# A change to a kernel

A Trainium2 kernel in raw Bass for eight cores. Each change is traced through the code before it is run; then its result is given, and at the end why.

## The inputs

From the reference program:

~~~python
D_MODEL = 1024
BATCH = 8
SEQ = 2048
DEPTH = 4
DEC_BATCH = 128
DEC_SEQ = 4
PAST_LEN = 16384
PAGE_SIZE = 128
EPS = 1e-6
N_A = (DEPTH + 1) // 2
N_B = DEPTH // 2
CHUNK = 128
D_V = 2 * D_MODEL
H_A = 8
HD_A = D_V // H_A
POOL_WINDOWS = (2, 4, 8, 16)
N_POOL_GROUPS = len(POOL_WINDOWS)
GD_B = D_MODEL // N_POOL_GROUPS
POOL_BUF = max(POOL_WINDOWS) - 1
D_FF = 2816
CONV_W = 3
kernel_name = "hybrid_gmlp_pool_convffn_step"
def setup_inputs(seed: int = 0) -> dict:
    key = jax.random.key(seed)
    ks = jax.random.split(key, 20)
    f32 = jnp.float32
    nrm = lambda k, shape, s: jax.random.normal(k, shape, f32) * s
    return {
        "x_prompt": nrm(ks[0], (BATCH, SEQ, D_MODEL), 1.0),
        "x_sample": nrm(ks[1], (DEC_BATCH, DEC_SEQ, D_MODEL), 1.0),
        "state_pool": nrm(ks[2], (N_B, DEC_BATCH, POOL_BUF, D_MODEL), 1.0),
        "state_ffn_conv": nrm(ks[3], (DEPTH, DEC_BATCH, CONV_W - 1, D_FF), 0.5),
        "norm_mix": 1.0 + nrm(ks[4], (DEPTH, D_MODEL), 0.05),
        "norm_ffn": 1.0 + nrm(ks[5], (DEPTH, D_MODEL), 0.05),
        "norm_final": 1.0 + nrm(ks[6], (D_MODEL,), 0.05),
        "w_in_a": nrm(ks[7], (N_A, D_MODEL, 2 * D_V), D_MODEL ** -0.5),
        "g_v_a": 1.0 + nrm(ks[8], (N_A, D_V), 0.05),
        "w_s_a": nrm(ks[9], (N_A, H_A, CHUNK, CHUNK), CHUNK ** -0.5),
        "b_s_a": 1.0 + nrm(ks[10], (N_A, H_A, CHUNK), 0.05),
        "w_out_a": nrm(ks[11], (N_A, D_V, D_MODEL), D_V ** -0.5),
        "w_pool_b": nrm(ks[12], (N_B, N_POOL_GROUPS, GD_B, GD_B), GD_B ** -0.5),
        "scale_b": 1.0 + nrm(ks[13], (N_B, D_MODEL), 0.1),
        "w_gate": nrm(ks[14], (DEPTH, D_MODEL, D_FF), D_MODEL ** -0.5),
        "w_val": nrm(ks[15], (DEPTH, D_MODEL, D_FF), D_MODEL ** -0.5),
        "conv_w": nrm(ks[16], (DEPTH, CONV_W, D_FF), CONV_W ** -0.5),
        "conv_b": nrm(ks[17], (DEPTH, D_FF), 0.01),
        "w_down": nrm(ks[18], (DEPTH, D_FF, D_MODEL), D_FF ** -0.5),
    }
~~~

## The kernel

This version passes the check below. Parts that the changes do not touch are left out, as marked.

~~~python
import numpy as np
from contextlib import ExitStack
import concourse.bass as bass
import concourse.mybir as mybir
from concourse.bass_utils import run_bass_kernel_spmd
F32 = mybir.dt.float32
BF16 = mybir.dt.bfloat16
I32 = mybir.dt.int32
AF = mybir.ActivationFunctionType
ALU = mybir.AluOpType
N_CORES = 8
D = 1024
DFF = 2816
DV = 2048
DEPTH = 4
SEQ = 2048
NSEQ = 16
NG = 2
NP = 1024
NS = 32
NT = NP + NS
TB = [0, 384, 768, 1056]
TW = [384, 384, 288]
TT = 384
KC = 8
FC = 22
# ... lines 27 to 35 left out
        self.reads = []
# ... lines 37 to 51 left out
class Eng:
# ... lines 53 to 68 left out
    def op(self, fn, reads=(), writes=(), dsem=None):
        best = {}
        def add(t, raw):
            k = t.sem.name
            if k not in best:
                best[k] = [t, raw]
            else:
                if best[k][0].val < t.val:
                    best[k][0] = t
                best[k][1] = best[k][1] or raw
        for r in reads:
            for o in r.overl:
                if o.last_write is not None:
                    add(o.last_write, True)
                if r.space == "ps":
                    for t in o.reads:
                        add(t, False)
        for w in writes:
            for o in w.overl:
                if o.last_write is not None:
                    add(o.last_write, False)
                for t in o.reads:
                    add(t, False)
# ... lines 92 to 95 left out
        ins = fn(self.h)
        self.nops += 1
        if dsem is not None:
            dsem.count += 16
            ins.then_inc(dsem.sem, 16)
            tick = Tick(dsem.sem, dsem.count, dict(self.know))
        else:
            self.count += 1
            ins.then_inc(self.sem, 1)
# ... lines 105 to 118 left out
def tiles_of(c0, c1):
    return [t for t in range(3) if TB[t] < c1 and c0 < TB[t + 1]]
def build_program():
# ... lines 122 to 156 left out
    with es:
# ... lines 158 to 167 left out
        def alloc(name, shape, dt, off=None, pieces=None):
            b = Buf()
            nb = int(np.prod(shape[1:])) * esz(dt)
            if off is None:
                off = cursor[0]
                cursor[0] = al(off + nb)
            assert off + nb <= base + ARENA_BYTES, (name, off + nb - base, ARENA_BYTES)
            b.t = nc.alloc_sbuf_tensor_at(name, list(shape), dt, offset=off)
            b.off, b.nb, b.end = off, nb, al(off + nb)
            b.r = {}
            if pieces is None:
                b.r[None] = Res(reg, "sb", off, off + nb, name)
            else:
                for key, lo, hi in pieces:
                    b.r[key] = Res(reg, "sb", off + lo * esz(dt), off + hi * esz(dt), f"{name}{key}")
            b.all = list(b.r.values())
            return b
        def virt(name, i):
            return Res(reg, "v_" + name, i, i + 1, f"{name}{i}")
        def grid(nrow):
            return [((k, tt), k * NT + TB[tt], k * NT + TB[tt + 1]) for k in range(nrow) for tt in range(3)]
        def slots(n, w):
            return [((i,), i * w, (i + 1) * w) for i in range(n)]
        xT = alloc("xT", [128, KC, NT], F32, pieces=grid(KC))
        ring = alloc("ring", [128, RING // 2], BF16, pieces=[])
# ... lines 193 to 195 left out
        onesb = alloc("onesb", [128, 128], BF16)
        epsb = alloc("epsb", [128, 1], F32)
        pvd = alloc("pvd", [128, KC, 12], F32)
        pvf = alloc("pvf", [128, FC, 16], F32, pieces=[((i,), i * 128, min((i + 1) * 128, FC * 16)) for i in range(3)])
        msmf = alloc("msmf", [32, 8, 32], F32)
        msmf.all = [virt("msmf", i) for i in range(8)]
        msmp = alloc("msmp", [32, 8, 32], BF16)
        brow = alloc("brow", [1, 2, 8, 32], BF16)
        brow.all = [virt("brow", i) for i in range(16)]
        browM = alloc("browM", [128, 2, 512], BF16)
        browM.all = [virt("browM", i) for i in range(16)]
        band = alloc("band", [128, 4, BANDW], BF16)
        zl = alloc("zl", [128, 2, D], BF16, pieces=slots(2, D))
        convhist = alloc("convhist", [128, DEPTH, FC, 2], F32,
                         pieces=[((l, f), (l * FC + f) * 2, (l * FC + f + 1) * 2) for l in range(DEPTH) for f in range(FC)])
        rstd = alloc("rstd", [128, NT], F32, pieces=[((tt,), TB[tt], TB[tt + 1]) for tt in range(3)])
        gfin = alloc("gfin", [128, D], F32, off=rstd.off)
        stg = alloc("stg", [128, 2, D], F32, pieces=slots(2, D))
        vstat = alloc("vstat", [128, 4, 4], F32, pieces=slots(4, 4))
        nwt = alloc("nwt", [128, 2], F32)
        ASb = alloc("ASb", [128, FC, 8, 6], F32, pieces=[((f,), f * 48, (f + 1) * 48) for f in range(FC)])
        cin = alloc("cin", [128, 3, 128], F32, pieces=slots(3, 128))
        cout = alloc("cout", [128, 3, 128], F32, pieces=slots(3, 128))
        junk = alloc("junk", [128, 1024], BF16)
        nws = alloc("nws", [128, 3, 4], F32, pieces=slots(3, 4))
        hst = alloc("hst", [128, 3, 4], F32, pieces=slots(3, 4))
        PH = cursor[0]
        hB = alloc("hB", [128, KC, NT], BF16, off=PH, pieces=grid(KC))
        UB = alloc("UB", [128, EC, NT], BF16, off=hB.end, pieces=grid(EC))
        gvb = alloc("gvb", [128, DV], F32, off=UB.end)
        wsf = alloc("wsf", [128, 8, 128], F32, off=gvb.end)
        wsp = alloc("wsp", [128, 2, 8 * 128], BF16, off=wsf.end, pieces=slots(2, 1024))
        vsb = alloc("vsb", [128, DV], F32, off=wsp.end, pieces=slots(2, 1024))
        vb = alloc("vb", [128, 2, DV], BF16, off=vsb.end, pieces=[((i, h), i * DV + h * 1024, i * DV + (h + 1) * 1024) for i in range(2) for h in range(2)])
        mT = alloc("mT", [128, FC, NT], BF16, off=hB.end, pieces=grid(FC))
        cb = alloc("cb", [128, 4, 384], F32, off=mT.end, pieces=slots(4, 384))
        cst = alloc("cst", [128, FC * 16], F32, off=mT.end)
        sqb = alloc("sqb", [128, 2, KC, 384], BF16, off=cb.end, pieces=[((i, k), (i * KC + k) * 384, (i * KC + k + 1) * 384) for i in range(2) for k in range(KC)])
        h47 = alloc("h47", [128, KC, 47], F32, off=sqb.end)
        pmB = alloc("pmB", [128, KC, NS], BF16, off=h47.end)
        sqx = alloc("sqx", [128, 2, 288], BF16, off=pmB.end, pieces=slots(2, 288))
        def sq_of(tt, kc):
            if tt == 2 and kc < 2:
                return sqx.t[:, kc, :], sqx.r[(kc,)]
            return sqb.t[:, tt % 2, kc, 0:TW[tt]], sqb.r[(tt % 2, kc)]
# ... lines 241 to 246 stand in the diff
        bank_r = [Res(reg, "ps", b * 2048, (b + 1) * 2048, f"bank{b}") for b in range(8)]
        def bank(b, c0=0, c1=512):
            return psum[:, b * 512 + c0: b * 512 + c1]
        def mksem(n):
            return es.enter_context(nc.semaphore(n))
        es.enter_context(nc.Block())
        PE = Eng("pe", nc.tensor, mksem("s_pe"), self_safe=True)
        ACT = Eng("act", nc.scalar, mksem("s_act"))
        DVE = Eng("dve", nc.vector, mksem("s_dve"))
        POOL = Eng("pool", nc.gpsimd, mksem("s_pool"))
        SP = Eng("sp", nc.sync, mksem("s_sp"))
        dsems = []
        def newdsem(n):
            d = DmaSem(mksem(n))
            dsems.append(d)
            return d
        NRS = 10
        ring_sem = [newdsem(f"d_ring{i}") for i in range(NRS)]
        ring_v = [virt("ringsem", i) for i in range(NRS)]
        stg_ld = [newdsem(f"d_stgl{i}") for i in range(2)]
        stg_st = [newdsem(f"d_stgs{i}") for i in range(2)]
        xs_ld = [newdsem(f"d_xs{i}") for i in range(3)]
# ... lines 269 to 298 left out
        def pe(cost, fn, reads, writes):
            PE.op(fn, reads=reads, writes=writes)
            vt[0] += cost
# ... lines 302 to 316 left out
        def hold():
            b = nb()
            held.add(b)
# ... lines 320 to 325 left out
        for g in range(NG):
            for l in range(DEPTH):
                j = l // 2
                if l % 2 == 0:
                    for u in range(4):
                        plan(("U", g, l, u), w_in_a[j], u * 512, 512, KC)
                    for u in range(4):
                        plan(("V", g, l, u), w_in_a[j], DV + u * 512, 512, KC)
                    for q in range(4):
                        plan(("O", g, l, q), w_out_a[j], q * 256, 256, EC)
                else:
                    plan(("P", g, l), w_pool_b[j], 0, 256, KC)
                for u in range(6):
                    cw = min(512, DFF - u * 512)
                    plan(("G", g, l, u), w_gate[l], u * 512, cw, KC)
                    plan(("A", g, l, u), w_val[l], u * 512, cw, KC)
                for dc in range(KC):
                    plan(("D", g, l, dc), w_down[l], dc * 128, 128, FC)
# ... lines 344 to 375 left out
        POOL.op(lambda e: e.memset(onesb.t[:], 1.0), writes=onesb.all)
# ... lines 377 to 382 left out
        def xs_of(g, c):
            return (xq, c - 3, xq_ld) if g == 0 and 3 <= c < 6 else (xs, c % 3, xs_ld)
        def load_x(g, c, held_for=()):
            n = 128 if c < 8 else NS
            src = x_prompt[g * NP + c * 128:g * NP + (c + 1) * 128, :] if c < 8 else x_sample[g * NS:(g + 1) * NS, :]
# ... lines 388 to 404 left out
        def tr_pvd(e):
            for kc in range(KC):
                i = e.transpose(bank(7, kc * 16, kc * 16 + 11), vecs[0:11, kc * 128:(kc + 1) * 128], ident.t[0:11, 0:11])
            return i
        def pvd_part():
            PE.op(tr_pvd, reads=vec_r + stg_guard + ident.all, writes=[bank_r[7]])
            DVE.op(lambda e: e.tensor_copy(out=pvd.t[:, :, 0:11], in_=bank(7, 0, 128).rearrange("p (k c) -> p k c", c=16)[:, :, 0:11]),
                   reads=[bank_r[7]], writes=pvd.all)
        DVE.op(lambda e: e.tensor_copy(out=identB.t[:], in_=ident.t[:]), reads=ident.all, writes=identB.all)
        def rsqrt(n, k):
            vr = [vstat.r[(k,)]]
            x, y, t = vstat.t[0:n, k, 2:3], vstat.t[0:n, k, 3:4], nwt.t[0:n, 0:1]
            DVE.op(lambda e: e.tensor_scalar(out=y.bitcast(I32), in0=x.bitcast(I32), scalar1=-0.5, scalar2=float(0x5F3759DF), op0=ALU.mult, op1=ALU.add), reads=vr, writes=vr)
            for it, c in enumerate((-3.0, -12.0, -768.0)):
                DVE.op(lambda e: e.scalar_tensor_tensor(out=t, in0=y, scalar=x, in1=y, op0=ALU.mult, op1=ALU.mult), reads=vr, writes=nwt.all)
                DVE.op(lambda e: e.scalar_tensor_tensor(out=y, in0=t, scalar=c, in1=y, op0=ALU.add, op1=ALU.mult), reads=vr + nwt.all, writes=vr)
            DVE.op(lambda e: e.tensor_scalar(out=y, in0=y, scalar1=-1.0 / 8192, scalar2=None, op0=ALU.mult), reads=vr, writes=vr)
            return y, vr
        sflip = [0]
        def row_stats(n, src, srcr, width):
# ... lines 425 to 428 left out
            DVE.op(lambda e: e.tensor_scalar(out=vstat.t[0:n, k, 2:3], in0=vstat.t[0:n, k, 0:1], scalar1=EPS, scalar2=None, op0=ALU.add),
                   reads=[vstat.r[(k,)]], writes=[vstat.r[(k,)]])
            return rsqrt(n, k)
        def span(c):
            return c * 128, (128 if c < 8 else NS)
        def x_src(g, c):
            return x_prompt[g * NP + c * 128:g * NP + (c + 1) * 128, :] if c < 8 else x_sample[g * NS:(g + 1) * NS, :]
        def newton(bf, w):
            x, t, y = (bf.t[:, i, 0:w] for i in range(3))
            xr, tr, yr = ([bf.r[(i,)]] for i in range(3))
            DVE.op(lambda e: e.tensor_scalar(out=y.bitcast(I32), in0=x.bitcast(I32), scalar1=-0.5, scalar2=float(0x5F3759DF), op0=ALU.mult, op1=ALU.add), reads=xr, writes=yr)
            for c in (-3.0, -12.0, -768.0):
                DVE.op(lambda e: e.tensor_tensor(out=t, in0=y, in1=y, op=ALU.mult), reads=yr, writes=tr)
                DVE.op(lambda e: e.tensor_tensor(out=t, in0=t, in1=x, op=ALU.mult), reads=tr + xr, writes=tr)
                DVE.op(lambda e: e.scalar_tensor_tensor(out=y, in0=t, scalar=c, in1=y, op0=ALU.add, op1=ALU.mult), reads=tr + yr, writes=yr)
            DVE.op(lambda e: e.tensor_scalar(out=y, in0=y, scalar1=-1.0 / 8192, scalar2=None, op0=ALU.mult), reads=yr, writes=yr)
        def h_stat(g, tt):
# ... lines 446 to 451 left out
            DVE.op(lambda e: e.tensor_scalar(out=hst.t[:, 0, 0:3], in0=hst.t[:, 0, 0:3], scalar1=EPS, scalar2=None, op0=ALU.add), reads=[hst.r[(0,)]], writes=[hst.r[(0,)]])
            newton(hst, 3)
            for i, c in enumerate(cs):
                n = span(c)[1]
                bf, k, _ = xs_of(g, c)
                DVE.op(lambda e: e.scalar_tensor_tensor(out=ht.t[0:n, i, :], in0=bf.t[0:n, k, :], scalar=hst.t[0:n, 2, i:i + 1], in1=gmix.t[0:n, :], op0=ALU.mult, op1=ALU.mult),
                       reads=[bf.r[(k,)], hst.r[(2,)]] + gmix.all, writes=[ht.r[(i,)]])
        def h_mm(g, c):
# ... lines 460 to 463 left out
            def f(e):
                for kc in range(KC):
# ... lines 466 to 469 left out
            ACT.op(lambda e: e.activation(out=hB.t[:, :, col0:col0 + n], in_=pv[:, :, 0:n], func=AF.Copy),
                   reads=[bank_r[b], bank_r[b + 1]], writes=[hB.r[(kc, tt)] for kc in range(KC)])
# ... lines 472 to 474 left out
        def x_path(g, c):
# ... lines 476 to 479 left out
            def f(e):
                for kc in range(KC):
                    i = e.transpose(pv[:, kc, 0:n], stg.t[0:n, k, kc * 128:(kc + 1) * 128], ident.t[0:n, 0:n])
                return i
            pe(1.7, f, [stg.r[(k,)]] + ident.all, [bank_r[b], bank_r[b + 1]])
            tt = tiles_of(col0, col0 + n)[0]
            ACT.op(lambda e: e.activation(out=xT.t[:, :, col0:col0 + n], in_=pv[:, :, 0:n], func=AF.Copy),
                   reads=[bank_r[b], bank_r[b + 1]], writes=[xT.r[(kc, tt)] for kc in range(KC)])
        def y_path(g, c, given=None):
            col0, n = span(c)
            tt = tiles_of(col0, col0 + n)[0]
            b = npair()
            pv = psum[0:n, b * 512:b * 512 + 1024]
            def f(e):
                for kc in range(KC):
                    i = e.transpose(pv[:, kc * 128:(kc + 1) * 128], xT.t[:, kc, col0:col0 + n], ident.t[:])
                return i
            pe(1.7, f, [xT.r[(kc, tt)] for kc in range(KC)] + ident.all, [bank_r[b], bank_r[b + 1]])
            rs, rr = given or row_stats(n, pv, [bank_r[b], bank_r[b + 1]], D)
            bf, si, sem = (xs, c % 3, y_st) if given else (stg, c % 2, stg_st)
            DVE.op(lambda e: e.scalar_tensor_tensor(out=bf.t[0:n, si, :], in0=pv, scalar=rs, in1=gfin.t[0:n, :], op0=ALU.mult, op1=ALU.mult),
                   reads=[bank_r[b], bank_r[b + 1]] + rr + gfin.all, writes=[bf.r[(si,)]])
            dst = y_prompt[g * NP + col0:g * NP + col0 + 128, :] if c < 8 else y_sample[g * NS:(g + 1) * NS, :]
            SP.op(lambda e: e.dma_start(out=dst, in_=bf.t[0:n, si, :]), reads=[bf.r[(si,)]], dsem=sem[si])
        def token_stats(tt, toks, groups, sqv):
# ... lines 505 to 514 stand in the diff
            newton(nws, groups[-1][2])
# ... lines 516 to 527 stand in the diff
                   reads=[bank_r[b]] + epsb.all, writes=[rstd.r[(tt,)]])
            ACT.op(lambda e: e.activation(out=rstd.t[:, cs], in_=rstd.t[:, cs], func=AF.Exp, scale=-0.5), reads=[rstd.r[(tt,)]], writes=[rstd.r[(tt,)]])
        def norm_hB(tt, gidx, k0):
            cs = slice(TB[tt], TB[tt + 1])
            for kc in range(k0, k0 + 4):
                DVE.op(lambda e: e.scalar_tensor_tensor(out=hB.t[:, kc, cs], in0=xT.t[:, kc, cs], scalar=pvd.t[:, kc, gidx:gidx + 1],
                                                        in1=rstd.t[:, cs], op0=ALU.mult, op1=ALU.mult),
                       reads=[xT.r[(kc, tt)], rstd.r[(tt,)]] + pvd.all, writes=[hB.r[(kc, tt)]])
        def pool_tile(g, l, tt, done):
            j = l // 2
            sq0 = g * 8
            wp = ensure(("P", g, l))
            wpv = wp["view"]
            chunks = [c for c in range(9) if tiles_of(*((lambda a: (a[0], a[0] + a[1]))(span(c))))[0] == tt]
            def zv(c, ec, n=128):
                if c == 8:
                    return mT.t[0:NS, 18 + ec // 2, 768 + (ec % 2) * 128:768 + (ec % 2 + 1) * 128]
                return mT.t[0:n, 10 + ec, c * 128:(c + 1) * 128]
            def zr(c, ec):
                return mT.r[(18 + ec // 2, 2)] if c == 8 else mT.r[(10 + ec, c // 3)]
            def z_half(c, h):
                col0, n = span(c)
                b = nb()
                def f(e):
                    for q in range(2):
                        for cc in range(2):
                            kc = 4 * h + 2 * q + cc
                            i = e.matmul(bank(b, q * 256, (q + 1) * 256)[0:n, :], lhsT=hB.t[:, kc, col0:col0 + n], rhs=wpv[:, kc, :],
                                         start=(cc == 0), stop=(cc == 1))
                    return i
                pe(0.45, f, wp["res"] + [hB.r[(4 * h + q, tt)] for q in range(4)], [bank_r[b]])
                if c == 8:
                    out = mT.t[0:NS, 18 + 2 * h:20 + 2 * h, 768:1024]
                    inn = bank(b)[0:NS, :].rearrange("p (a b) -> p a b", b=256)
                else:
                    out = mT.t[:, 10 + 4 * h:14 + 4 * h, col0:col0 + 128]
                    inn = bank(b).rearrange("p (a b) -> p a b", b=128)
                ACT.op(lambda e: e.activation(out=out, in_=inn, func=AF.Copy, scale=nws.t[0:n, 2, c - 3 * tt:c - 3 * tt + 1]),
                       reads=[bank_r[b], nws.r[(2,)]], writes=[zr(c, 4 * h + q) for q in range(4)])
            def hist_load():
                POOL.op(lambda e: e.dma_start(out=mT.t[0:120, 18:22, 0:256], in_=state_pool[j, sq0 * 15:(sq0 + 8) * 15, :].rearrange("r (a b) -> r a b", b=256)),
                        writes=[mT.r[(18 + q, 0)] for q in range(4)], dsem=hist_sem)
            def hist_mm():
                b = nb()
                def f(e):
                    for kc in range(KC):
                        i = e.matmul(bank(b, kc * NS, (kc + 1) * NS), lhsT=mT.t[0:120, 18 + kc // 2, (kc % 2) * 128:(kc % 2 + 1) * 128],
                                     rhs=band.t[0:120, kc // 2, 304:304 + NS], start=True, stop=True)
                    return i
                pe(0.4, f, [mT.r[(18 + q, 0)] for q in range(4)] + band.all, [bank_r[b]])
                ACT.op(lambda e: e.activation(out=pmB.t[:, :, :], in_=bank(b, 0, KC * NS).rearrange("p (k c) -> p k c", c=NS), func=AF.Copy),
                       reads=[bank_r[b]], writes=pmB.all)
            def stats():
# ... lines 581 to 587 stand in the diff
                           reads=[xT.r[(kc, 2)] for kc in range(KC)] + pvd.all, writes=h47.all)
            def pool_rows():
                b = npair()
                def f(e):
                    for kc in range(KC):
                        i = e.transpose(psum[0:47, b * 512 + kc * 128:b * 512 + (kc + 1) * 128], h47.t[:, kc, :], ident.t[:])
                    return i
                pe(1.7, f, h47.all + ident.all, [bank_r[b], bank_r[b + 1]])
                ACT.op(lambda e: e.activation(out=stg.t[0:47, 1, :], in_=psum[0:47, b * 512:b * 512 + 1024], func=AF.Copy, scale=nws.t[0:47, 2, 3:4]),
                       reads=[bank_r[b], bank_r[b + 1], nws.r[(2,)]], writes=[stg.r[(1,)]])
                SP.op(lambda e: e.dma_start(out=pool_sample[j].rearrange("(s r) d -> s r d", r=15)[sq0:sq0 + 8, 11:15, :], in_=stg.t[15:47, 1, :]),
                      reads=[stg.r[(1,)]], dsem=stg_st[1])
                if g == NG - 1:
                    SP.op(lambda e: e.dma_start(out=pool_prompt[j, :, :], in_=stg.t[0:15, 1, :]), reads=[stg.r[(1,)]], dsem=stg_st[1])
            def o_mm(ec):
                gi = ec // 2
                c0 = 3 * tt
                mms = []
                rds = list(band.all)
                if tt > 0:
                    mms.append((0, 16, zv(c0 - 1, ec), band.t[:, gi, 128:144]))
                    rds.append(zr(c0 - 1, ec))
                elif g > 0:
# ... lines 611 to 620 left out
                if tt == 2:
                    mms.append((256, NS, zv(8, ec), band.t[0:NS, gi, 336:336 + NS]))
                    rds.append(zr(8, ec))
                    for cc in range(2):
                        kc = 2 * gi + cc
                        mms.append((256, NS, wpv[:, kc, (ec % 2) * 128:(ec % 2 + 1) * 128], pmB.t[:, kc, :]))
# ... lines 627 to 629 left out
                    for n, (off, w, lt, rh) in enumerate(mms):
                        i = e.matmul(bank(b, off, off + w), lhsT=lt, rhs=rh, start=(n == 0), stop=(n == len(mms) - 1), skip_group_check=True)
                    return i
                pe(0.3, f, rds, [bank_r[b]])
                cs = slice(TB[tt], TB[tt + 1])
                DVE.op(lambda e: e.scalar_tensor_tensor(out=xT.t[:, ec, cs], in0=bank(b, 0, TW[tt]), scalar=pvd.t[:, ec, 9 + j:10 + j], in1=xT.t[:, ec, cs],
                                                        op0=ALU.mult, op1=ALU.add),
                       reads=[bank_r[b], xT.r[(ec, tt)]] + pvd.all, writes=[xT.r[(ec, tt)]])
                square(ec, tt)
            def s_zlast():
                if tt == 0:
                    hist_load()
                if tt == 1:
                    hist_mm()
                if tt == 2:
                    after(6.0, pool_rows)
            def s_o(q):
                for ec in (2 * q, 2 * q + 1):
                    o_mm(ec)
                if q == 3 and tt == 2:
                    release(("P", g, l))
                    if g + 1 < NG:
# ... lines 652 to 658 stand in the diff
                after(8.0 + 1.0 * i, lambda c=c, h=h: z_half(c, h))
# ... lines 660 to 670 stand in the diff
            def s3():
                norm_hB(tt, gidx, 4)
                done()
            after(d0, s1)
            after(d0 + 1.5, s2)
            after(d0 + 4.6, lambda: norm_hB(tt, gidx, 0))
            after(d0 + 7.2, s3)
        def tile_done(g, l, tt, nxt, sid):
            if nxt[0] == "final":
                cs = range(3 * tt, 3 * tt + 3)
                if g + 1 < NG:
                    for c in cs:
# ... lines 683 to 693 stand in the diff
        def conv_state_load(g, l):
            r0 = g * 16
            for ci, f0, nf in blocks:
                SP.op(lambda e: e.dma_start(out=cin.t[0:nf * 16, ci, :], in_=state_ffn[l, r0:r0 + 16, f0 * 128:(f0 + nf) * 128].rearrange("r (f c) -> f r c", c=128)),
                      writes=[cin.r[(ci,)]], dsem=cin_ld[ci])
        def conv_state_turn():
            b = nb()
            def f(e):
                for ci, f0, nf in blocks:
                    i = e.transpose(bank(b, f0 * 16, (f0 + nf) * 16), cin.t[0:nf * 16, ci, :], ident.t[0:nf * 16, 0:nf * 16])
                return i
            pe(0.7, f, cin.all + ident.all, [bank_r[b]])
            ACT.op(lambda e: e.activation(out=ASb.t[:, :, :, 0:2], in_=bank(b, 0, FC * 16).rearrange("p (f s r) -> p f s r", s=8, r=2), func=AF.Copy),
                   reads=[bank_r[b]], writes=ASb.all)
        def conv_outputs(g, l):
            r0 = g * 16
            b = nb()
            def f(e):
                for ci, f0, nf in blocks:
                    i = e.transpose(bank(b, ci * 128, (ci + 1) * 128)[0:nf * 16, :], cst.t[:, f0 * 16:(f0 + nf) * 16], ident.t[:])
                return i
            pe(0.7, f, cst.all + ident.all, [bank_r[b]])
# ... lines 716 to 719 left out
            for ci, f0, nf in blocks:
                SP.op(lambda e: e.dma_start(out=conv_sample[l, r0:r0 + 16, f0 * 128:(f0 + nf) * 128].rearrange("r (f c) -> f r c", c=128), in_=cout.t[0:nf * 16, ci, :]),
# ... lines 722 to 733 left out
        def ws_turn():
            for hb in range(2):
# ... lines 736 to 742 left out
                DVE.op(lambda e: e.tensor_tensor(out=wsf.t[:, 4 * hb:4 * hb + 4, :], in0=bank(b).rearrange("p (a b) -> p a b", b=128),
# ... lines 744 to 755 left out
        def pvf_turn():
# ... lines 757 to 762 left out
            for ci, f0, nf in blocks:
                DVE.op(lambda e: e.tensor_copy(out=pvf.t[:, f0:f0 + nf, :], in_=bank(b, f0 * 16, (f0 + nf) * 16).rearrange("p (r f) -> p f r", f=nf)),
# ... lines 765 to 793 left out
        def gmlp(g, l, sid):
            j = l // 2
            sr0 = g * NS
            d0 = 26.0 if (g == 0 and l == 0) else 0.5
            after(d0, lambda: SP.op(lambda e: e.dma_start(out=gvb.t[:], in_=g_v_a[j].partition_broadcast(128)), writes=gvb.all, dsem=gvb_sem))
# ... lines 799 to 802 left out
            for us in ((0, 1), (2,), (3,)):
                for tt in range(3):
                    cs = slice(TB[tt], TB[tt + 1])
                    for ec in [4 * u + q for u in us for q in range(4)]:
                        require(("h", sid, tt))
# ... lines 808 to 810 left out
                        def f(e):
                            for kc in range(KC):
                                i = e.matmul(bank(b, 0, TW[tt]), lhsT=wu["view"][:, kc, q * 128:(q + 1) * 128], rhs=hB.t[:, kc, cs], start=(kc == 0), stop=(kc == KC - 1))
                            return i
                        pe(TW[tt] / 300.0, f, wu["res"] + [hB.r[(kc, tt)] for kc in range(KC)], [bank_r[b]])
                        ACT.op(lambda e: e.activation(out=UB.t[:, ec, cs], in_=bank(b, 0, TW[tt]), func=AF.Gelu_apprx_tanh),
# ... lines 817 to 824 left out
            def v_half(c, h):
                col0, n = span(c)
                tt = tiles_of(col0, col0 + n)[0]
                def f(e):
                    for u in (2 * h, 2 * h + 1):
                        for kc in range(KC):
                            i = e.matmul(psum[0:n, u * 512:(u + 1) * 512], lhsT=hB.t[:, kc, col0:col0 + n], rhs=wvs[u]["view"][:, kc, :], start=(kc == 0), stop=(kc == KC - 1))
                    return i
                pe(3.45, f, wvs[2 * h]["res"] + wvs[2 * h + 1]["res"] + [hB.r[(kc, tt)] for kc in range(KC)], bank_r[2 * h:2 * h + 2])
# ... lines 834 to 838 left out
            def vb_half(c, h):
                n = span(c)[1]
                hs = slice(h * 1024, (h + 1) * 1024)
                DVE.op(lambda e: e.tensor_tensor(out=vb.t[0:n, c % 2, hs], in0=vsb.t[0:n, hs], in1=gvb.t[0:n, hs], op=ALU.mult),
                       reads=[vsb.r[(h,)]] + gvb.all, writes=[vb.r[(c % 2, h)]])
            def v_stat(c):
# ... lines 845 to 847 left out
                DVE.op(lambda e: e.tensor_scalar(out=vstat.t[0:n, k, 2:3], in0=vstat.t[0:n, k, 0:1], scalar1=vstat.t[0:n, k, 1:2], scalar2=EPS, op0=ALU.add, op1=ALU.add), reads=vr, writes=vr)
# ... lines 849 to 852 left out
                else:
                    DVE.op(lambda e: e.tensor_scalar(out=msmp.t[:, :, :], in0=msmf.t[:, :, :], scalar1=vstat.t[0:NS, k, 3:4], scalar2=None, op0=ALU.mult),
                           reads=msmf.all + vr, writes=msmp.all)
            def v_out():
                so = stg.t[0:NS, :, :].rearrange("p a b -> p (a b)")
                DVE.op(lambda e: e.scalar_tensor_tensor(out=so, in0=vsb.t[0:NS, :], scalar=vstat.t[0:NS, 0, 3:4], in1=gvb.t[0:NS, :], op0=ALU.mult, op1=ALU.mult),
                       reads=vsb.all + [vstat.r[(0,)]] + gvb.all, writes=stg.all)
                SP.op(lambda e: e.dma_start(out=gmlp_v[j, sr0:sr0 + NS, :], in_=so), reads=stg.all, dsem=stg_st[0])
            def s_part(c):
# ... lines 862 to 864 left out
                def f(e):
                    if c < 8:
                        for m in range(4):
                            e.matmul(bank(4 + m), lhsT=onesb.t[32 * m:32 * m + 1, 0:128], rhs=browM.t[32 * m:32 * m + 1, j, :], start=True, stop=False, skip_group_check=True)
# ... lines 869 to 872 left out
                    for ec in range(EC):
                        o = bank(7, ec * NS, (ec + 1) * NS)
                        e.matmul(o, lhsT=vb.t[0:n, k, ec * 128:(ec + 1) * 128], rhs=msmp.t[0:NS, ec // 2, :], start=True, stop=False)
                        i = e.matmul(o, lhsT=onesb.t[0:1, 0:128], rhs=brow.t[0:1, j, ec // 2, :], start=False, stop=True)
                    return i
                rds = [vb.r[(k, 0)], vb.r[(k, 1)]] + onesb.all
# ... lines 879 to 883 left out
                else:
                    s_in, s_rd = bank(7).rearrange("p (a b) -> p a b", b=NS), [bank_r[7]]
                DVE.op(lambda e: e.tensor_tensor(out=UB.t[:, :, col0:col0 + n], in0=s_in, in1=UB.t[:, :, col0:col0 + n], op=ALU.mult),
# ... lines 887 to 902 left out
            def s_last():
                s_part(8)
                tags.add(("s8", sid))
# ... lines 906 to 911 left out
            def mm(dc, tt):
                if tt == 2:
                    require(("s8", sid))
                wu = ensure(("O", g, l, dc // 2))
                b = nb()
                cs = slice(TB[tt], TB[tt + 1])
                def f(e):
                    for ec in range(EC):
                        i = e.matmul(bank(b, 0, TW[tt]), lhsT=wu["view"][:, ec, (dc % 2) * 128:(dc % 2 + 1) * 128], rhs=UB.t[:, ec, cs], start=(ec == 0), stop=(ec == EC - 1))
                    return i
                pe(TW[tt] / 150.0, f, wu["res"] + [UB.r[(ec, tt)] for ec in range(EC)], [bank_r[b]])
                return b
            for half in range(2):
                for tt in range(3):
                    for dc in range(4 * half, 4 * half + 4):
                        residual(mm(dc, tt), dc, tt, "std")
                        if dc == 7:
                            tile_done(g, l, tt, ("std", 4 + l), sid + 1)
                        tick()
                release(("O", g, l, 2 * half))
                release(("O", g, l, 2 * half + 1))
        def require_all():
            while evq:
                evq.pop(0)[2]()
        def residual(b, dc, tt, sq):
# ... lines 937 to 943 stand in the diff
                ACT.op(lambda e: e.activation(out=sv, in_=xT.t[:, dc, cs], func=AF.Square), reads=[xT.r[(dc, tt)]], writes=[sr])
                ACT.op(lambda e: e.activation(out=hB.t[:, dc, cs], in_=xT.t[:, dc, cs], func=AF.Copy, scale=pvd.t[:, dc, sq[1]:sq[1] + 1]), reads=[xT.r[(dc, tt)]] + pvd.all, writes=[hB.r[(dc, tt)]])
        def ffn(g, l, sid, nxt, from_pool):
            if from_pool:
                steps = [(fc, tt) for us in ((0, 1), (2,), (3,), (4,), (5,)) for tt in range(3) for u in us for fc in range(4 * u, min(4 * u + 4, FC))]
            else:
                steps = [(fc, tt) for tts in ((0, 1), (2,)) for u in (0, 1) for tt in tts for fc in range(4 * u, 4 * u + 4)]
                steps += [(fc, tt) for u in range(2, 6) for tt in range(3) for fc in range(4 * u, min(4 * u + 4, FC))]
            gv = {}
            def stage1(i):
                fc, tt = steps[i]
                require(("h", sid, tt))
                u = fc // 4
                wg, wa = ensure(("G", g, l, u)), ensure(("A", g, l, u))
                gb, ab = hold(), hold()
                gv[i] = ab
                nt = TW[tt]
                cs = slice(TB[tt], TB[tt + 1])
                fo = (fc % 4) * 128
                hr = [hB.r[(kc, tt)] for kc in range(KC)]
                h0 = 2 if tt else 0
                def mmx(w, b, halo, off):
                    hs = slice(TB[tt] - halo, TB[tt + 1])
                    def f(e):
                        for kc in range(KC):
                            ins = e.matmul(bank(b, off, off + halo + nt), lhsT=w["view"][:, kc, fo:fo + 128], rhs=hB.t[:, kc, hs], start=(kc == 0), stop=(kc == KC - 1))
                        return ins
                    rds = hr + ([hB.r[(kc, tt - 1)] for kc in range(KC)] if halo else [])
# ... lines 972 to 980 left out
                npr = nt if tt < 2 else NP - TB[2]
# ... lines 982 to 985 left out
                elif tt == 0:
# ... lines 987 to 990 left out
                cr = [cb.r[(cu,)]]
                ACT.op(lambda e: e.activation(out=cb.t[:, cu, 0:nt], in_=bank(gb, 2, 2 + nt), func=AF.Identity,
                                              bias=pvf.t[:, fc, 12 + l:13 + l], scale=pvf.t[:, fc, 3 * l + 2:3 * l + 3]),
                       reads=br + pvr, writes=cr)
                for s in (1, 0):
                    DVE.op(lambda e: e.scalar_tensor_tensor(out=cb.t[:, cu, 0:npr], in0=bank(gb, s, s + npr), scalar=pvf.t[:, fc, 3 * l + s:3 * l + s + 1],
                                                            in1=cb.t[:, cu, 0:npr], op0=ALU.mult, op1=ALU.add),
                           reads=br + cr + pvr, writes=cr)
                if tt == 2:
                    cv = cb.t[:, cu, npr:nt].rearrange("p (s t) -> p s t", t=4)
                    for s in (1, 0):
                        DVE.op(lambda e: e.scalar_tensor_tensor(out=cv, in0=ASb.t[:, fc, :, s:s + 4], scalar=pvf.t[:, fc, 3 * l + s:3 * l + s + 1],
                                                                in1=cv, op0=ALU.mult, op1=ALU.add),
                               reads=[ASb.r[(fc,)]] + cr + pvr, writes=cr)
                    DVE.op(lambda e: e.tensor_copy(out=convhist.t[:, l, fc, :], in_=bank(gb, npr, npr + 2)), reads=br, writes=[convhist.r[(l, fc)]])
            def stage2(i):
                fc, tt = steps[i]
                cu = i % 4
                nt = TW[tt]
                ACT.op(lambda e: e.activation(out=cb.t[:, cu, 0:nt], in_=cb.t[:, cu, 0:nt], func=AF.Silu), reads=[cb.r[(cu,)]], writes=[cb.r[(cu,)]])
                DVE.op(lambda e: e.tensor_tensor(out=mT.t[:, fc, TB[tt]:TB[tt + 1]], in0=cb.t[:, cu, 0:nt], in1=bank(gv[i], 0, nt), op=ALU.mult),
                       reads=[cb.r[(cu,)], bank_r[gv[i]]], writes=[mT.r[(fc, tt)]])
# ... lines 1013 to 1019 left out
            def mm(dc, tt):
                wu = ensure(("D", g, l, dc))
                b = nb()
                cs = slice(TB[tt], TB[tt + 1])
                def f(e):
                    for fc in range(FC):
                        i = e.matmul(bank(b, 0, TW[tt]), lhsT=wu["view"][:, fc, :], rhs=mT.t[:, fc, cs], start=(fc == 0), stop=(fc == FC - 1))
                    return i
                pe(TW[tt] / 109.0, f, wu["res"] + [mT.r[(fc, tt)] for fc in range(FC)], [bank_r[b]])
                return b
            ACT.op(lambda e: e.activation(out=cst.t[:, :].rearrange("p (f s r) -> p f s r", s=8, r=2), in_=ASb.t[:, :, :, 4:6], func=AF.Copy), reads=ASb.all, writes=cst.all)
            after(4.0, lambda: conv_outputs(g, l))
            if g == NG - 1:
                after(12.0, lambda: prompt_outputs(l))
            if nxt[0] == "pool":
                after(6.0, lambda: conv_state_load(g, l + 1))
                after(30.0, conv_state_turn)
            if nxt[0] == "final":
                after(1.0, lambda: SP.op(lambda e: e.dma_start(out=gfin.t[:], in_=norm_final[0].partition_broadcast(128)), writes=gfin.all, dsem=gfin_sem))
                if g + 1 < NG:
                    def hs(t):
                        h_stat(g + 1, t)
                        if t < 2:
                            for c in range(3 * t + 3, 3 * t + 6):
                                load_x(g + 1, c)
                    def hm(c):
                        h_mm(g + 1, c)
                        if c % 3 == 2:
                            tags.add(("h", sid + 1, c // 3))
                    after(0.4, lambda: load_gmix(SP))
                    for c in range(3):
                        after(5.0, lambda c=c: load_x(g + 1, c))
                    for t in range(3):
# ... lines 1053 to 1059 stand in the diff
                    residual(mm(dc, tt), dc, tt, sq)
                    tick()
                release(("D", g, l, dc))
            for tt in range(3):
                for dc in range(nh, 8):
                    residual(mm(dc, tt), dc, tt, sq)
                    if tt == 2:
                        release(("D", g, l, dc))
                    if dc == 7:
                        tile_done(g, l, tt, nxt, sid + 1)
                    tick()
        def first_stat(t):
            h_stat(0, t)
            if t == 0:
                for c in range(6, 9):
                    load_x(0, c)
                pump()
        def first_mm(c):
            h_mm(0, c)
            if c % 3 == 2:
                tags.add(("h", 0, c // 3))
        for t in range(3):
            at((0.0, 2.5, 9.5)[t], lambda t=t: first_stat(t))
# ... lines 1083 to 1091 left out
        sid = 0
        for g in range(NG):
            for l in range(DEPTH):
                if l % 2 == 0:
                    gmlp(g, l, sid)
                    sid += 1
                if l == DEPTH - 1:
                    nxt = ("final",)
                elif l % 2 == 0:
                    nxt = ("pool", l + 1)
                else:
                    nxt = ("std", l + 1)
                ffn(g, l, sid, nxt, l % 2 == 1)
                sid += 1
# ... lines 1106 to 1133 left out
def make_in_maps(inputs, n_cores=N_CORES):
# ... lines 1135 to 1147 left out
    xp = f(inputs["x_prompt"]); xs = f(inputs["x_sample"])
    sp = f(inputs["state_pool"]); sf = f(inputs["state_ffn_conv"])
    maps = []
    for c in range(n_cores):
        m = dict(shared)
        m["x_prompt"] = xp[c]
        m["x_sample"] = np.ascontiguousarray(xs[c * NSEQ:(c + 1) * NSEQ].reshape(NSEQ * 4, D))
# ... lines 1155 to 1173 left out
~~~

## The check

Each version is built for the chip and then run in the instruction-level simulator with its race detector on. The run must end, and the outputs must be finite and agree with the reference within bounds. A version can fail by a data race, a semaphore race, a deadlock, NaN or inf, wrong values, a read of memory that it has not written, or a refusal by the build. The simulator fills memory that was never written with NaN and refuses most reads of bytes that still belong to an earlier tile.

## Change 1, to the kernel above

~~~diff
--- before.py
+++ after.py
@@ -241,6 +241,7 @@
         xs = alloc("xs", [128, 3, D], F32, off=mT.end, pieces=slots(3, D))
         xq = alloc("xq", [128, 3, D], F32, off=UB.end, pieces=slots(3, D))
         ht = alloc("ht", [128, 3, D], BF16, off=xs.end, pieces=slots(3, D))
+        hacc = alloc("hacc", [128, 3, 384], F32, off=xs.end, pieces=slots(3, 384))
         gmix = alloc("gmix", [128, D], F32, off=ht.end)
         assert max(sqx.end, vb.end, gmix.end) <= base + ARENA_BYTES
         psum = es.enter_context(nc.psum_tensor("psum", [128, 4096], F32))
@@ -505,10 +506,10 @@
             b = nb()
             def f(e):
                 for i, t0, n in toks:
-                    for kc in range(KC):
-                        ins = e.matmul(bank(b, i, i + 1)[0:n, :], lhsT=sqv(kc)[0][:, t0 - TB[tt]:t0 - TB[tt] + n], rhs=onesb.t[:, 0:1], start=(kc == 0), stop=(kc == KC - 1))
+                    for kc in (5, 6, 7):
+                        ins = e.matmul(bank(b, i, i + 1)[0:n, :], lhsT=sqv(tt, kc)[0][:, t0 - TB[tt]:t0 - TB[tt] + n], rhs=onesb.t[:, 0:1], start=(kc == 5), stop=(kc == KC - 1))
                 return ins
-            pe(0.35 * len(toks), f, [sqv(kc)[1] for kc in range(KC)] + onesb.all, [bank_r[b]])
+            pe(0.15 * len(toks), f, [sqv(tt, kc)[1] for kc in (5, 6, 7)] + onesb.all, [bank_r[b]])
             for n, c0, c1 in groups:
                 DVE.op(lambda e: e.tensor_scalar(out=nws.t[0:n, 0, c0:c1], in0=bank(b, c0, c1)[0:n, :], scalar1=1.0 / D, scalar2=EPS, op0=ALU.mult, op1=ALU.add),
                        reads=[bank_r[b]], writes=[nws.r[(0,)]])
@@ -516,12 +517,24 @@
         def ssq_mm(b, tt, dcs):
             def f(e):
                 for dc in dcs:
-                    i = e.matmul(bank(b, 0, TW[tt]), lhsT=onesb.t[:], rhs=hB.t[:, dc, TB[tt]:TB[tt + 1]], start=(dc == 0), stop=(dc == KC - 1))
+                    i = e.matmul(bank(b, 0, TW[tt]), lhsT=onesb.t[:], rhs=hB.t[:, dc, TB[tt]:TB[tt + 1]], start=(dc == dcs[0]), stop=(dc == dcs[-1]))
                 return i
             pe(0.16 * len(dcs), f, [hB.r[(dc, tt)] for dc in dcs] + onesb.all, [bank_r[b]])
         def square(dc, tt):
             cs = slice(TB[tt], TB[tt + 1])
             ACT.op(lambda e: e.activation(out=hB.t[:, dc, cs], in_=xT.t[:, dc, cs], func=AF.Square), reads=[xT.r[(dc, tt)]], writes=[hB.r[(dc, tt)]])
+        def own(tt, dc):
+            return hB.t[:, dc, TB[tt]:TB[tt + 1]], hB.r[(dc, tt)]
+        def fold(tt, dc, sqv, last):
+            acc, ar = (hacc.t[:, tt, 0:TW[tt]], hacc.r[(tt,)]) if last else (cb.t[:, 1 + tt, 0:TW[tt]], cb.r[(1 + tt,)])
+            v, r = sqv(tt, dc)
+            if dc == 1:
+                v0, r0 = sqv(tt, 0)
+                DVE.op(lambda e: e.tensor_tensor(out=acc, in0=v0, in1=v, op=ALU.add), reads=[r0, r], writes=[ar])
+            elif dc < 5:
+                DVE.op(lambda e: e.tensor_tensor(out=acc, in0=v, in1=acc, op=ALU.add), reads=[r, ar], writes=[ar])
+            else:
+                DVE.op(lambda e: e.tensor_tensor(out=v, in0=v, in1=acc, op=ALU.add), reads=[r, ar], writes=[r])
         def norm_rstd(b, tt):
             cs = slice(TB[tt], TB[tt + 1])
             ACT.op(lambda e: e.activation(out=rstd.t[:, cs], in_=bank(b, 0, TW[tt]), func=AF.Ln, bias=epsb.t[:, 0:1], scale=1.0 / D),
@@ -581,7 +594,7 @@
                 toks = [(i, c * 128, span(c)[1]) for i, c in enumerate(chunks)]
                 if tt == 2:
                     toks.append((3, NP - 15, 47))
-                token_stats(tt, toks, [(128, 0, 3)] if tt < 2 else [(128, 0, 2), (NS, 2, 3), (47, 3, 4)], lambda kc: sq_of(tt, kc))
+                token_stats(tt, toks, [(128, 0, 3)] if tt < 2 else [(128, 0, 2), (NS, 2, 3), (47, 3, 4)], sq_of)
                 if tt == 2:
                     T0 = NP - 15
                     DVE.op(lambda e: e.tensor_tensor(out=h47.t[:, :, :], in0=xT.t[:, :, T0:NT], in1=pvd.t[:, :, l:l + 1].broadcast_to([128, KC, 47]), op=ALU.mult),
@@ -652,7 +665,7 @@
                         ACT.op(lambda e: e.activation(out=zl.t[:, j, :].rearrange("p (a b) -> p a b", b=128), in_=mT.t[:, 10:18, 896:1024], func=AF.Copy),
                                reads=[mT.r[(10 + q, 2)] for q in range(8)], writes=[zl.r[(j,)]])
                 if q == 3:
-                    std_norm(tt, 4 + l, done, 2.0)
+                    std_norm(tt, 4 + l, done, 2.0, range(KC))
             after(2.5, stats)
             zs = [(c, h) for h in range(2) for c in chunks]
             for i, (c, h) in enumerate(zs):
@@ -660,11 +673,11 @@
             after(13.1, s_zlast)
             for q in range(4):
                 after(16.0 + 1.8 * q, lambda q=q: s_o(q))
-        def std_norm(tt, gidx, done, d0):
+        def std_norm(tt, gidx, done, d0, dcs):
             b = []
             def s1():
                 b.append(hold())
-                ssq_mm(b[0], tt, range(KC))
+                ssq_mm(b[0], tt, dcs)
             def s2():
                 norm_rstd(b[0], tt)
                 held.remove(b[0])
@@ -683,11 +696,11 @@
                         after(6.0 + 5.0 * (c % 3), lambda c=c: y_path(g, c))
                 else:
                     after(1.2, lambda: token_stats(tt, [(i, c * 128, span(c)[1]) for i, c in enumerate(cs)], [(128, 0, 3)] if tt < 2 else [(128, 0, 2), (NS, 2, 3)],
-                                                   lambda kc: (hB.t[:, kc, TB[tt]:TB[tt + 1]], hB.r[(kc, tt)])))
+                                                   own))
                     for c in cs:
                         after(1.3 + 2.0 * (c % 3), lambda c=c: y_path(g, c, (nws.t[0:span(c)[1], 2, c % 3:c % 3 + 1], [nws.r[(2,)]])))
             elif nxt[0] == "std":
-                std_norm(tt, nxt[1], lambda: tags.add(("h", sid, tt)), 2.5)
+                std_norm(tt, nxt[1], lambda: tags.add(("h", sid, tt)), 2.5, (5, 6, 7))
             else:
                 pool_tile(g, nxt[1], tt, lambda: tags.add(("h", sid, tt)))
         blocks = [(ci, ci * 8, min(8, FC - ci * 8)) for ci in range(3)]
@@ -937,7 +950,9 @@
             cs = slice(TB[tt], TB[tt + 1])
             DVE.op(lambda e: e.tensor_tensor(out=xT.t[:, dc, cs], in0=bank(b, 0, TW[tt]), in1=xT.t[:, dc, cs], op=ALU.add),
                    reads=[bank_r[b], xT.r[(dc, tt)]], writes=[xT.r[(dc, tt)]])
-            if sq == "std":
+            if sq and 2 <= dc < 7:
+                fold(tt, dc - 1, sq_of if len(sq) == 2 else own, sq == "fin")
+            if sq in ("std", "fin"):
                 square(dc, tt)
             elif sq:
                 sv, sr = sq_of(tt, dc)
@@ -1053,7 +1068,7 @@
                         after(16.0 + 18.0 * t, lambda t=t: hs(t))
                     for c in range(9):
                         after(25.0 + 18.0 * (c // 3) + 3.0 * (c % 3), lambda c=c: hm(c))
-            sq = {"final": "std" if g == NG - 1 else None, "std": "std", "pool": nxt}[nxt[0]]
+            sq = {"final": "fin" if g == NG - 1 else None, "std": "std", "pool": nxt}[nxt[0]]
             nh = 2 if nxt[0] == "pool" else 4
             for dc in range(nh):
                 for tt in range(3):
~~~

### Trace

1. Hunks in order.
- `hacc` is added at `xs.end`, [128, 3, 384] F32, three slots.
- `token_stats` multiplies only kc 5, 6, 7, calls `sqv(tt, kc)`, and its cost falls to 0.15.
- `ssq_mm` takes its start and stop from `dcs[0]` and `dcs[-1]`.
- New `own` and `fold`. The accumulator is `cb` slot 1+tt, or `hacc` slot tt.
- `stats` passes `sq_of`; the final path passes `own`.
- `std_norm` gains `dcs`: `range(KC)` after the pool, (5, 6, 7) after "std".
- `residual` calls `fold` for dc 2..6, and "fin" joins "std" for `square`.
- `sq` for the last group is "fin".

2. Does the sum cover all eight rows once? `residual` at dc=2 calls `fold(tt, 1)`: acc = v0+v1. At dc=3, 4, 5 it adds v2, v3, v4. At dc=6 the else branch writes v5 = v5+acc. Rows 6 and 7 are untouched. Matmuls over 5, 6, 7 therefore give v0..v7. The sum stored in row 5 is rounded to bf16 per element, an error of the same kind as the squares already carry, averaged over 128 partitions.

3. Are the start flags right? `token_stats` starts at kc==5 and stops at 7, one column per token group, groups in sequence. Each start clears bits but not data, and finished columns are not added to again. `ssq_mm` with (5, 6, 7) starts at 5; with `range(KC)`, `dcs[0]` is 0 and `dcs[-1]` is 7. The pool path squares through `square(ec, tt)` in `s_o` without a fold, so it rightly takes all eight.

4. Do all `sq` values dispatch? "std" and "fin" have length 3 and choose `own`. `nxt` = ("pool", l+1) has length 2 and chooses `sq_of`. None (final of group 0) is stopped by `if sq and`. `gmlp` passes "std", and its tile_done uses ("std", 4 + l), so (5, 6, 7) meets a fold there too. An FFN followed by "std" also folds. The group-0 final uses neither `own` nor a fold: with g+1<NG, `y_path` computes its own row stats.

5. Does fold read squares already written? At dc the fold takes dc-1, whose square was issued by an earlier `residual` call. It is issued on DVE with reads=[r, ar], and `Eng.op` adds a tick for each overlapping last write, so DVE waits on ACT's square. The dc==1 case lists r0 and r. The in-place step writes [r], and the matmuls read row 5's resource. ACT's later square waits only on the `xT` write, issued before the fold, so no cycle arises.

6. Pool case, tile 2: `sq_of(2, 0)` and `sq_of(2, 1)` are `sqx`, 288 wide, equal to TW[2]. Rows 2..7 share `sqb` slot 0 with tile 0. Tile 0's stats fire after 2.5. Tile 1's six products cost 384/109 ≈ 3.5 each, about 21 in all, so those stats are issued before tile 2's rows are written. The 47-token group reads offset 1009-768 = 241 to 288, inside the row.

7. What else lives in `cb` slots 1..3? From hB.end: mT is 22·1056·2 = 46464 bytes, so `cb` spans 46464..52608 and slots 1..3 start at 48000, 49536 and 51072. `cst` takes 22·16·4 = 1408 bytes from 46464, inside slot 0 (1536). The deferred `conv_outputs`, reading `cst` 4.0 later, is untouched. `sqb` starts at 52608. Pool work uses `mT`, `h47`, `pmB`, `sqb` and `stg`, not `cb`. The D products read all `mT` rows, so their tile's stage2 must already have consumed `cb`.

8. In `gmlp`, UB ends at 33792, gvb at 41984, wsf at 46080, wsp at 50176, vsb at 58368, vb at 66560. Slot 1 lies in wsp; slot 2 straddles wsp and the first 896 bytes of vsb; slot 3 lies in vsb half 0. Is any wsp or vsb reader issued after the fold? The first fold comes at the third residual, tt=0, and touches only wsp. Printed `s_part(8)` reads `vb`, `msmp`, `onesb` and `brow`, none of these slots. Vsb is first touched at tt=1, dc=2, the seventh product at 2.56 each, about 18 units in. `v_out` reads vsb, and its call sits in left-out lines. An order after the fold would read overwritten bytes; no printed line shows that. This point stays open. A conflict in time between two engines is closed by `overl`.

9. Do accumulators survive between halves? In `gmlp` they stay live from dc=2 of half 0 to dc=6 of half 1. Printed code shows no writer of wsp or vsb inside that loop, though `ws_turn` and lines 906 to 911 are partly left out. Before "std" after an FFN, the next gmlp's gvb load is queued only when that gmlp begins, after every fold.

10. Last group: `y_path` with `given` writes `xs` slots (46464..58752) while tiles 1 and 2 still accumulate, since nh=4 starts all three tiles early. That would destroy `cb` accumulators, but `last` selects `hacc`, at 58752..63360. It shares bytes with `ht` (6144 bytes, so 4608 fits) and with `sqb` and `vb`, none used in the last final phase. `ht` is used only when g+1<NG or at the start. `gmix` begins at `ht.end`, beyond `hacc`.

11. Are the operands legal? Every fold is a `tensor_tensor` with SBUF inputs at partition 0, so both start in one quadrant, and none is in PSUM. Mixed F32 and BF16 operands match `vb_half`, which multiplies F32 into BF16, and the Trainium skill states the VectorE computes in FP32. Accumulators are written across TW[tt] before being read.

12. Does the lower cost disturb the queue? `nws` is reused per tile. In the last group the `y_path` calls come at 1.3 to 5.3, while the next tile's four products take about 14 before its stats. A fraction of a unit does not reorder these.

13. The arithmetic, lifetimes and ordering hold wherever lines are printed. The riskiest new access is `cb` slot 1+tt over vsb in `gmlp`, with `v_out` as the late reader in doubt. For the output stage the line `if last else (cb.t[:, 1 + tt, ...` keeps the sums off `xs`. The forecast is a pass, with wrong values the main alternative.

Verdict before the run: it passes the check (chance of passing: 82 in 100).

### Result

The version passed the check. It also gave the right result on a Trainium2 chip.

## Why change 1 passed

A near version read memory that it had not written, or went out of bounds:

~~~text
RuntimeError: Attempt to read data for sbuf tensor cb_78 (id: 42) accessed memory that's potentially conflicting with
  - xs_84 (line 175, 
~~~

From that version to this one:

~~~diff
--- before.py
+++ after.py
@@ -242,4 +242,5 @@
         xq = alloc("xq", [128, 3, D], F32, off=UB.end, pieces=slots(3, D))
         ht = alloc("ht", [128, 3, D], BF16, off=xs.end, pieces=slots(3, D))
+        hacc = alloc("hacc", [128, 3, 384], F32, off=xs.end, pieces=slots(3, 384))
         gmix = alloc("gmix", [128, D], F32, off=ht.end)
         assert max(sqx.end, vb.end, gmix.end) <= base + ARENA_BYTES
@@ -525,6 +526,6 @@
         def own(tt, dc):
             return hB.t[:, dc, TB[tt]:TB[tt + 1]], hB.r[(dc, tt)]
-        def fold(tt, dc, sqv):
-            acc, ar = cb.t[:, 1 + tt, 0:TW[tt]], cb.r[(1 + tt,)]
+        def fold(tt, dc, sqv, last):
+            acc, ar = (hacc.t[:, tt, 0:TW[tt]], hacc.r[(tt,)]) if last else (cb.t[:, 1 + tt, 0:TW[tt]], cb.r[(1 + tt,)])
             v, r = sqv(tt, dc)
             if dc == 1:
@@ -951,6 +952,6 @@
                    reads=[bank_r[b], xT.r[(dc, tt)]], writes=[xT.r[(dc, tt)]])
             if sq and 2 <= dc < 7:
-                fold(tt, dc - 1, own if sq == "std" else sq_of)
-            if sq == "std":
+                fold(tt, dc - 1, sq_of if len(sq) == 2 else own, sq == "fin")
+            if sq in ("std", "fin"):
                 square(dc, tt)
             elif sq:
@@ -1068,5 +1069,5 @@
                     for c in range(9):
                         after(25.0 + 18.0 * (c // 3) + 3.0 * (c % 3), lambda c=c: hm(c))
-            sq = {"final": "std" if g == NG - 1 else None, "std": "std", "pool": nxt}[nxt[0]]
+            sq = {"final": "fin" if g == NG - 1 else None, "std": "std", "pool": nxt}[nxt[0]]
             nh = 2 if nxt[0] == "pool" else 4
             for dc in range(nh):
~~~

In the last group's final phase `nh` is 4, so by the end of the first loop all three tiles hold a partial sum. When tile 0 finishes, `y_path` with `given` writes `xs` slots while tiles 1 and 2 are still folding. Counted from `hB.end`, `xs` slot 0 is 46464..50560 and slot 1 is 50560..54656; `cb` slots 2 and 3 are 49536..51072 and 51072..52608. `cb` sums would therefore be overwritten. The key `"fin"` makes `fold` choose `hacc`, at 58752..63360, which starts where `xs` ends and stays below `gmix` at 64896. Its other sharers, `ht`, `sqb` and `vb`, have no printed use during those folds.

The near version passed `"std"` for that phase and always used `cb.t[:, 1 + tt, 0:TW[tt]]`. Its message names a read of `cb` conflicting with `xs`. The pair is likely a tile 1 fold reading slot 2 after `y_path` wrote `xs` slot 0. The `overl` ticks order such accesses in time but do not preserve the overwritten sum. The rule comes from the code's offsets and from the message: a running sum must not share bytes with a buffer written between its first and its last fold. Before this change no sum was carried in `cb` there.

The trace in hindsight. The forecast was right. Step 10 decided it: it placed the `xs` writes among the unfinished folds and recounted `hacc` at 58752..63360. Step 5 is false in "waits only on the `xT` write": `square` also lists `writes=[hB.r[(dc, tt)]]`, so `Eng.op` adds that row's earlier accesses as well. Step 12 is false in "the next tile's four products take about 14" where the next tile is tile 2: 4 × 288/109 is about 10.6, still beyond 5.3. Step 8 left `v_out` reading `vsb` open because its call sits in left-out lines; the passing outputs settle that no wrong `gmlp_v` results. Step 9 also rested partly on left-out lines.

To carry over. When a running sum is put into a buffer that shares bytes with others, list for every phase that uses it the writers of those bytes between the first and the last fold, deferred output steps included; semaphore ordering of the accesses does not keep the value.
